# A change to a kernel

A Trainium2 kernel in Tile for eight cores. Each change is traced through the code before it is run; then its result is given, and at the end why.

## The inputs

From the reference program:

~~~python
D_MODEL = 1024
BATCH = 1
SEQ = 1024
DEPTH = 2
N_MIXERS = 2
N_POOL_LAYERS = (DEPTH + 1) // 2
N_MLSTM_LAYERS = DEPTH // 2
POOL_WINDOWS = (2, 4, 8, 16)
N_POOL_GROUPS = len(POOL_WINDOWS)
POOL_GROUP_DIM = D_MODEL // N_POOL_GROUPS
N_HEADS = 4
DV = D_MODEL // N_HEADS
DQK = DV // 2
CHUNK = 64
QK_W = N_HEADS * DQK
V_W = N_HEADS * DV
MLSTM_IN_W = 2 * QK_W + 2 * V_W + 2 * N_HEADS
D_FF = int(math.ceil(8 * D_MODEL / 3 / 256) * 256)
EPS = 1e-6
kernel_name = "hybrid_pool_mlstm_swiglu_trunk"
_drawn_inputs = setup_float32
def setup_float32(seed: int = 0) -> dict:
    key = jax.random.key(0)
    ks = jax.random.split(key, 16)
    f32 = jnp.float32
    nrm = lambda k, shape, s: jax.random.normal(k, shape, f32) * s
    fgate_bias = jnp.linspace(3.0, 6.0, N_HEADS, dtype=f32)
    gate_bias = jnp.concatenate([
        nrm(ks[6], (N_MLSTM_LAYERS, N_HEADS), 0.1),
        fgate_bias[None, :] + nrm(ks[7], (N_MLSTM_LAYERS, N_HEADS), 0.1)], axis=-1)
    return {
        "x": nrm(ks[0], (BATCH, SEQ, D_MODEL), 1.0),
        "pool_norm": 1.0 + nrm(ks[1], (N_POOL_LAYERS, D_MODEL), 0.02),
        "pool_w": nrm(ks[2], (N_POOL_LAYERS, N_POOL_GROUPS, POOL_GROUP_DIM, POOL_GROUP_DIM), POOL_GROUP_DIM ** -0.5),
        "pool_scale": 0.5 + nrm(ks[3], (N_POOL_LAYERS, D_MODEL), 0.05),
        "mlstm_norm": 1.0 + nrm(ks[4], (N_MLSTM_LAYERS, D_MODEL), 0.02),
        "mlstm_w_in": nrm(ks[5], (N_MLSTM_LAYERS, D_MODEL, MLSTM_IN_W), D_MODEL ** -0.5),
        "mlstm_gate_bias": gate_bias,
        "mlstm_head_norm": 1.0 + nrm(ks[8], (N_MLSTM_LAYERS, V_W), 0.02),
        "mlstm_w_out": nrm(ks[9], (N_MLSTM_LAYERS, V_W, D_MODEL), V_W ** -0.5),
        "ffn_norm": 1.0 + nrm(ks[10], (DEPTH, D_MODEL), 0.02),
        "ffn_w_in": nrm(ks[11], (DEPTH, D_MODEL, 2 * D_FF), D_MODEL ** -0.5),
        "ffn_w_out": nrm(ks[12], (DEPTH, D_FF, D_MODEL), D_FF ** -0.5),
        "final_norm": 1.0 + nrm(ks[13], (D_MODEL,), 0.02),
    }
def setup_float32(seed=0):
    import zlib
    import numpy as np
    out = dict(_drawn_inputs(seed))
    spreads = {}
    factors = {'pool_norm': 4.416, 'mlstm_norm': 3.206, 'mlstm_head_norm': 6.903, 'final_norm': 2.741}
    for name, (base, spread) in spreads.items():
        noise = np.random.default_rng([zlib.crc32(name.encode()), seed]).standard_normal(out[name].shape)
        drawn = base * np.exp(spread * noise) if base else spread * noise
        out[name] = __import__('jax').numpy.asarray(drawn.astype(out[name].dtype))
    for name, factor in factors.items():
        out[name] = (out[name] * factor).astype(out[name].dtype)
    return out
def setup_inputs():
    return {k: jnp.asarray(v).astype(jnp.bfloat16) for k, v in setup_float32(0).items()}
~~~

## The kernel

This version passes the check below. Parts that the changes do not touch are left out, as marked.

~~~python
import numpy as np
import ml_dtypes
import concourse.bass as bass
from concourse import mybir
from concourse.libnrt import (
    PhysicalAddress,
    get_dma_mask_from_physical,
    logical_to_physical_core_id,
)
F32 = mybir.dt.float32
BF16 = mybir.dt.bfloat16
ACTF = mybir.ActivationFunctionType
# ... lines 13 to 15 left out
D = 1024
KB = 8
T = 256
DFF = 2816
FH = DFF // 2
NF = FH // 128
# ... lines 22 to 33 left out
def _band_tables():
    band = np.zeros((4, 128, 4, 144), np.float32)
    band1 = np.zeros((128, 4, 128), np.float32)
# ... lines 37 to 66 left out
def kernel(tc, ins, outs):
# ... lines 68 to 71 left out
    pr = pid // 2
# ... lines 73 to 80 left out
    band1_d = nc.inline_tensor(band1_np.astype(bft).reshape(128, 4 * 128), name="bandd")
# ... lines 82 to 86 left out
    with ExitStack() as es:
        es.enter_context(tc.manual_schedule(engines={mybir.EngineType.PE, mybir.EngineType.Activation, mybir.EngineType.DVE}))
        const = es.enter_context(tc.tile_pool(name="const", bufs=1))
        wpool = es.enter_context(tc.tile_pool(name="wts", bufs=1))
        act_p = es.enter_context(tc.tile_pool(name="acts", bufs=1))
        work = es.enter_context(tc.tile_pool(name="work", bufs=3))
        ps = es.enter_context(tc.tile_pool(name="psum", bufs=1, space=bass.MemoryType.PSUM))
        def bank(dt=F32):
            return ps.tile([128, 512 if dt == F32 else 1024], dt, name="bank", tag="bank", bufs=8)
        SYNC = mybir.DependencyInfo(mybir.DependencyClass.Sync, mybir.DependencyReason.DATA)
        x = ins["x"]
        identb = const.tile([128, 128], BF16, name="identb")
        xh = act_p.tile([16, D], BF16, name="xh", tag="vt")
        xb = act_p.tile([128, 2, D], BF16, name="xb", tag="og")
# ... lines 101 to 126 stand in the diff
            depth = depth_now[0]
            inst = nc.sync.dma_start(dst, src)
            if len(loads) >= depth:
                tc.add_manual_dep(inst.ins, loads[-depth].ins.name, SYNC, reason="few loads in flight")
            loads.append(inst)
        w_in = ins["ffn_w_in"]
        w_out = ins["ffn_w_out"]
        wi = [[None] * 4 for _ in range(2)]
        wo = [[None] * 4 for _ in range(2)]
        def load_ffn(l, small_loads=None):
            for c, (b0, nb) in enumerate(CHUNKS):
                n = nb * 128
                tg = wpool.tile([128, KB, n], BF16, name=f"wg{l}{c}", tag=f"wg{c}")
                tu = wpool.tile([128, KB, n], BF16, name=f"wu{l}{c}", tag=f"wu{c}")
                for kh in range(2):
                    for t_, off in ((tg, 0), (tu, DFF)):
                        src = w_in[l, :, bass.ds(par * FH + (off + b0 * 128), n)].rearrange("(kb p) n -> p kb n", p=128)
# ... lines 144 to 147 left out
            for c, (b0, nb) in enumerate(CHUNKS):
                t_ = wpool.tile([128, nb, D], BF16, name=f"wo{l}{c}", tag=f"wo{c}")
# ... lines 150 to 154 left out
        wm = ins["mlstm_w_in"]
        wgt = wpool.tile([128, KB, 4], BF16, name="wgt")
        tabs = const.tile([128, 3, 128], F32, name="tabs")
        tri, maskbig, identf = tabs[:, 0, :], tabs[:, 1, :], tabs[:, 2, :]
        gb = const.tile([128, 4], BF16, name="gb")
        coef = const.tile([128, 16], F32, name="coef")
        gfin = const.tile([128, D], BF16, name="gfin")
        def cols(off, n):
            return wm[0, :, bass.ds(off, n)].rearrange("(kb p) n -> p kb n", p=128)
        def small_loads():
            nc.sync.dma_start(tabs[:], tab_d[:, :].rearrange("p (a t) -> p a t", a=3))
            nc.sync.dma_start(gb[:, 0:2], ins["mlstm_gate_bias"][0, bass.ds(par * 2, 2)].partition_broadcast(128))
# ... lines 167 to 173 stand in the diff
        wv, wog = wvo[:, :, 0:512], wvo[:, :, 512:1024]
        wmo = wpool.tile([128, 4, D], BF16, name="wmo")
        nc.sync.dma_start(wgt[:, :, 0:2], cols(par * 2 + 3072, 2))
        nc.sync.dma_start(wgt[:, :, 2:4], cols(par * 2 + 3076, 2))
        for kh in range(2):
            ks = slice(kh * 4, kh * 4 + 4)
# ... lines 180 to 182 left out
        for kh in range(2):
            ks = slice(kh * 4, kh * 4 + 4)
            wload(wog[:, ks], cols(par * 512 + 2048, 512)[:, ks])
        wmo_src = ins["mlstm_w_out"][0].rearrange("(b p) d -> p b d", p=128)
        for kh in range(2):
            wload(wmo[:, kh * 2 : kh * 2 + 2], wmo_src[:, kh * 2 : kh * 2 + 2])
        load_ffn(1)
        nc.sync.dma_start(gfin[:], ins["final_norm"][:].partition_broadcast(128))
        nc.scalar.preload_act_table_set(LNEXP)
        ones1 = const.tile([128, 128], BF16, name="ones1")
        nc.vector.memset(ones1[:], 1.0)
        wrm = const.tile([128, 512], BF16, name="wrm")
        nc.vector.memset(wrm[:], 0.0)
        ssq = const.tile([128, 4], F32, name="ssq")
        nc.vector.memset(ssq[:], 1.0)
        epsb = const.tile([128, 1], F32, name="epsb")
        nc.vector.memset(epsb[:], EPS)
        lneps = const.tile([128, 1], F32, name="lneps")
        nc.vector.memset(lneps[:], float(np.log(EPS)))
        ones_d = const.tile([128, 128], BF16, name="ones_d")
        nc.vector.memset(ones_d[:], 1.0 / D)
        ones_h = const.tile([128, 128], BF16, name="ones_h")
        nc.vector.memset(ones_h[:], 1.0 / 256)
        onesf = const.tile([128, 128], F32, name="onesf")
        nc.vector.memset(onesf[:], 1.0)
        zer = const.tile([128, 128], F32, name="zer")
        nc.vector.memset(zer[:], 0.0)
        def keep_warm(n):
# ... lines 211 to 217 stand in the diff
        rs = const.tile([128, 4], F32, name="rs")
        def ssq_split(src, np_, c):
            nc.scalar.activation(junk[0][0:np_, :], src[:, 0:512], ACTF.Square, accum_out=ssq[0:np_, c : c + 1])
            nc.vector.scalar_tensor_tensor(
                junk[1][0:np_, :], src[:, 512:D], 1.0, src[:, 512:D], op0=ALU.mult, op1=ALU.mult, accum_out=ssv[0:np_, c : c + 1]
            )
        def rstd_small(dst, src):
            nc.scalar.activation(dst, src, ACTF.Ln, scale=1.0 / D, bias=epsb[:])
            nc.scalar.activation(dst, dst, ACTF.Exp, scale=-0.5)
        def transposes(b):
            xp = bank(BF16)
# ... lines 229 to 277 stand in the diff
            nc.scalar.activation(sq, src, ACTF.Square)
            return sq
        def norm_mm(sqp, sqs, n0, n1):
            n = n1 - n0
            for jj in range(n):
                nc.tensor.matmul(sqp, lhsT=ones_d[:], rhs=sqs[:, jj, :], start=n0 + jj == 0, stop=n0 + jj == KB - 1)
        def rstd(sqp, n):
            rb = work.tile([128, n], F32, name="rb", tag=f"rb{n}", bufs=2)
            nc.scalar.activation(rb[:], sqp, ACTF.Ln, bias=epsb[:])
            nc.scalar.activation(rb[:], rb[:], ACTF.Exp, scale=-0.5)
            return rb
        def scale_h(xn, gv, rb, hs):
            for j in range(KB):
# ... lines 291 to 318 stand in the diff
                norm_mm(sqp[:, 0:128], r[dq], dq * 4, dq * 4 + 4)
            rb = rstd(sqp[:, 0:128], 128)
            scale_h(xn, gv, rb, HS[hf])
        xn0 = act_p.tile([128, KB, T], BF16, name="xn0", tag="xn")
        a0 = act_p.tile([128, NF, T], BF16, name="a0", tag="ffa")
        fblk = [(c, i) for c, (b0, nb) in enumerate(CHUNKS) for i in range(nb)]
        def ffn0_mm(gus, fs, hs, by_k):
            order = [(f, half, k) for f in fs for half in range(2) for k in range(KB)]
            if by_k:
                order = [(f, half, k) for k in range(KB) for f in fs for half in range(2)]
            n = hs.stop - hs.start
            for f, half, k in order:
                c, i = fblk[f]
                nc.tensor.matmul(
# ... lines 333 to 339 stand in the diff
        def ffn0_act(gu, f):
# ... lines 341 to 362 stand in the diff
        rcv = act_p.tile([128, 3, 520], BF16, name="rcv")
        scv = act_p.tile([128, 3, 4], F32, name="scv")
        def pair_send(cc, pieces):
            for arm in tc.SwitchCoreId([POOL], n=128):
                dst = arm.pa.phys ^ 1
                assert dst == logical_to_physical_core_id(arm.logical ^ 1, 0, trn_type="TRN2")
# ... lines 369 to 375 left out
        def quad_send(cc, src, dst, sem):
            for arm in tc.SwitchCoreId([POOL], n=128):
# ... lines 378 to 386 left out
                for k in range(3):
                    pa, _ = _bounce(arm.pa.phys, dsts[k])
                    transfers.append(
                        bass.RemoteDMATransfer(
                            dma_engine_mask=masks[k],
                            srcs=[src],
                            dsts=[bass.Dst(dst[:, k, :], rid=pa.rid, pnc=pa.pnc, write_sem=sem.sem)],
# ... lines 394 to 399 left out
        def out_half(mm, hf, hook1=None, hook2=None):
            hs = HS[hf]
            for dq in range(2):
                op = bank()
                for jj in range(4):
                    if dq == 1 and jj == 0 and hook1:
                        hook1()
                    if dq == 1 and jj == 2 and hook2:
                        hook2()
                    mm(dq * 4 + jj, op[:, jj * 128 : (jj + 1) * 128], hs)
                nc.scalar.copy(sb[:, hf, dq, :], op[:])
                hq = hT[:, dq * 4 : dq * 4 + 4, hs]
                nc.vector.tensor_tensor(hq, hq, op[:].rearrange("p (j t) -> p j t", j=4), op=ALU.add)
        def send_half(cc, rv, hf, sems):
            inc = pair_send(cc, [(rv[:, hf, dq, :], sb[:, hf, dq, :], sems[hf * 2 + dq]) for dq in range(2)])
            for dq in range(2):
                cc.wait_inc(sems[hf * 2 + dq], inc, acquire=[rv[:, hf, dq, :]])
        def recv_half(rv, hf):
            hs = HS[hf]
            r = []
            for dq in range(2):
                hq = hT[:, dq * 4 : dq * 4 + 4, hs]
                nc.vector.tensor_tensor(hq, hq, rv[:, hf, dq, :].rearrange("p (j t) -> p j t", j=4), op=ALU.add)
                r.append(square(hq, 4))
# ... lines 424 to 433 stand in the diff
            nc.scalar.preload_act_table_set(LNEXP)
            def mm_ffn0(j, o, hs):
                for c, (b0, nb) in enumerate(CHUNKS):
                    for i in range(nb):
                        f = b0 + i
                        nc.tensor.matmul(
                            o, lhsT=wo[0][c][:, i, j * 128 : (j + 1) * 128], rhs=a0[:, f, hs], start=f == 0, stop=f == NF - 1
                        )
            xm = act_p.tile([128, KB, T], BF16, name="xm", tag="xn")
            st = {}
            out_half(mm_ffn0, 0)
            send_half(cc, rv0, 0, cc.sems[0:4])
            out_half(
                mm_ffn0,
                1,
                lambda: st.update(r=recv_half(rv0, 0)),
                lambda: norm_half(st["r"], 0, xm, g_ml),
            )
            send_half(cc, rv0, 1, cc.sems[0:4])
# ... lines 453 to 458 left out
            qT = act_p.tile([128, 2, T], BF16, name="qT")
# ... lines 460 to 503 left out
            def proj_k(tb):
                o = proj_T(wk, 2, HS[tb])
                nc.vector.tensor_copy(kT[:, :, HS[tb]], o)
            def proj_q(tb):
                o = proj_T(wq, 2, HS[tb])
                nc.scalar.activation(qT[:, :, HS[tb]], o, ACTF.Copy, scale=float(128**-0.5))
            def gate_ln(tb):
                nc.scalar.activation(og[:, tb], og[:, tb], ACTF.Ln, bias=1.0)
                nc.scalar.activation(og[:, tb], og[:, tb], ACTF.Exp, scale=-1.0)
            def gate_hn(tb):
                for b in range(4):
                    nc.vector.tensor_scalar(og[:, tb, b, :], og[:, tb, b, :], hn[:, b : b + 1], None, op0=ALU.mult)
            def proj_o(tb):
                o = proj_T(wog, 4, HS[tb])
                nc.scalar.activation(og[:, tb], o, ACTF.Exp, scale=-1.0)
                gate_ln(tb)
                gate_hn(tb)
            gates_v(0)
            r1 = recv_half(rv0, 1)
            proj_k(0)
            cums(0)
# ... lines 525 to 530 stand in the diff
            cums(1)
            bcasts(1)
            sc = act_p.tile([128, 4], F32, name="sc")
            nc.vector.tensor_copy(sc[:, 2:4], Ml[:, :, T - 1])
            nc.vector.tensor_copy(sc[:, 0:2], Bb[:, :, T - 1])
            quad_send(cc, sc[:], scv[:], cc.sems[8])
            nam = work.tile([128, 2], F32, name="nam", bufs=1)
            nc.vector.tensor_scalar(nam[:], sc[:, 2:4], -1.0, None, op0=ALU.mult)
            wst = work.tile([128, 2, 2], F32, name="wst", bufs=1)
            for h in range(2):
                nc.scalar.activation(wst[:, :, h], atok[:, :, h], ACTF.Exp, bias=nam[:, h : h + 1])
            kw = act_p.tile([128, 2, 2, 128], BF16, name="kw", tag="kw")
            ktp = bank(BF16)
            for tb in range(2):
                for h in range(2):
                    i = tb * 2 + h
                    nc.tensor.transpose(ktp[:, i * 128 : (i + 1) * 128], kT[:, h, HS[tb]], identb[:])
            proj_q(1)
            op1 = proj_T(wog, 4, HS[1])
# ... lines 550 to 575 left out
            quad_send(cc, msg[:], rcv[:], cc.sems[9])
# ... lines 577 to 579 left out
            e4 = work.tile([128, 2, 4], F32, name="e4", bufs=1)
            pr4 = work.tile([128, 2, 4, 3], F32, name="pr4", bufs=1)
            nc.vector.tensor_tensor(
                pr4[:],
                coef[:, 0:12].rearrange("p (a b) -> p a b", a=4).unsqueeze(1).to_broadcast([128, 2, 4, 3]),
                btot.unsqueeze(2).to_broadcast([128, 2, 4, 3]),
                op=ALU.mult,
            )
            nc.vector.tensor_reduce(e4[:], pr4[:], axis=AX.X, op=ALU.add)
            nc.vector.tensor_tensor(e4[:, :, 0:3], e4[:, :, 0:3], amax, op=ALU.add)
            nc.vector.tensor_tensor(e4[:], e4[:], coef[:, 12:16].unsqueeze(1).to_broadcast([128, 2, 4]), op=ALU.add)
            mprev = work.tile([128, 2], F32, name="mprev", bufs=1)
            nc.vector.tensor_reduce(mprev[:], e4[:], axis=AX.X, op=ALU.max)
            nc.vector.tensor_tensor(e4[:], e4[:], mprev[:].unsqueeze(2).to_broadcast([128, 2, 4]), op=ALU.subtract)
            cf = work.tile([128, 2, 4], F32, name="cf", bufs=1)
            nc.scalar.activation(cf[:], e4[:], ACTF.Exp)
            dn = work.tile([128, 2, T], F32, name="dn", bufs=1)
            dp = work.tile([128, 2, T], F32, name="dp", bufs=1)
# ... lines 598 to 604 stand in the diff
            Ss = [bank(), bank()]
            def decay(hf):
                hs = HS[hf]
                for h in range(2):
                    nc.vector.tensor_scalar(dn[:, h, hs], Ml[:, h, hs], mprev[:, h : h + 1], 0.0, op0=ALU.subtract, op1=ALU.min)
                nc.scalar.activation(cM[:, :, hs], dn[:, :, hs], ACTF.Exp)
                for h in range(2):
                    nc.vector.tensor_scalar(dp[:, h, hs], Ml[:, h, hs], mprev[:, h : h + 1], 0.0, op0=ALU.subtract, op1=ALU.max)
                nc.scalar.activation(inter[:, :, hs], dp[:, :, hs], ACTF.Exp, scale=-1.0)
                nc.vector.tensor_tensor(qS[:, :, hs], qT[:, :, hs], cM[:, :, hs], op=ALU.mult)
                S = Ss[hf]
                nb = hf + 1
                for h in range(2):
# ... lines 618 to 624 stand in the diff
                else:
                    nc.vector.tensor_tensor(P0[:].rearrange("p h t -> p (h t)"), Ss[0][:, 0:256], A0[:].rearrange("p h t -> p (h t)"), op=ALU.mult)
            def emax(hf):
                hs = HS[hf]
# ... lines 629 to 644 stand in the diff
                for h in range(2):
                    ps_ = [P1[:, h, 0, :], P1[:, h, 1, :]] if hf else [P0[:, h, :]]
                    for dv in range(2):
                        o = num[:, (h * 2 + dv) * 128 : (h * 2 + dv + 1) * 128]
                        for tb, p_ in enumerate(ps_):
                            nc.tensor.matmul(
                                o, lhsT=vt[:, tb, h * 256 + dv * 128 : h * 256 + (dv + 1) * 128], rhs=p_, start=h + dv + tb == 0, stop=False, skip_group_check=True
                            )
# ... lines 653 to 671 stand in the diff
                sqn = work.tile([128, 512], BF16, name="sqn", tag="sq", bufs=4)
                nc.scalar.activation(sqn[:], num[:], ACTF.Square)
                d2 = work.tile([128, 256], F32, name="d2", tag="d2", bufs=2)
                nc.scalar.activation(d2[:], den[:, 0:256], ACTF.Square, scale=float(EPS**0.5))
                for h in range(2):
                    for dv in range(2):
                        i = h * 2 + dv
                        nc.tensor.matmul(
                            den[:, 256 + h * 128 : 384 + h * 128], lhsT=ones_h[:], rhs=sqn[:, i * 128 : (i + 1) * 128], start=dv == 0, stop=dv == 1, skip_group_check=True
                        )
                return d2
            nos = [work.tile([128, 512], F32, name=f"no{i}", tag=("no", "dn")[i], bufs=1) for i in range(2)]
            def post_b(hf, num, den, d2):
                dv2 = d2[:].rearrange("p (h t) -> p h t", h=2)
                nc.vector.tensor_tensor(dv2, dv2, em[:, :, HS[hf]], op=ALU.max)
                nc.vector.tensor_tensor(d2[:], d2[:], den[:, 256:512], op=ALU.add)
                nc.scalar.activation(d2[:], d2[:], ACTF.Ln)
                nc.scalar.activation(d2[:], d2[:], ACTF.Exp, scale=-0.5)
                nc.vector.tensor_tensor(nos[hf][:], num[:], og[:, hf].rearrange("p b t -> p (b t)"), op=ALU.mult)
            def post_c(hf, d2):
                nc.vector.tensor_tensor(
                    gT[:, :, HS[hf]].rearrange("p (h v) t -> p h v t", h=2),
                    nos[hf][:].rearrange("p (h v t) -> p h v t", h=2, v=2),
                    d2[:].rearrange("p (h t) -> p h t", h=2).unsqueeze(2).to_broadcast([128, 2, 2, 128]),
# ... lines 696 to 723 stand in the diff
                gu = bank()
                n = min(2, NF - f0)
                for k in range(KB):
                    for f in range(f0, f0 + n):
                        c, i = fblk[f]
                        for half in range(2):
                            o = gu[:, half * 256 + (f - f0) * 128 : half * 256 + (f - f0 + 1) * 128]
                            nc.tensor.matmul(
                                o,
                                lhsT=wi[1][c][half][:, k, i * 128 : (i + 1) * 128],
                                rhs=xn1[:, k, HS[tb]],
                                start=k == 0 and half == 0 and f == f0,
                                stop=k == KB - 1,
                                skip_group_check=True,
                            )
                return gu, n
            def in_act(tb, f0, gu, n):
                sg = work.tile([128, T], F32, name="sg", tag="sg", bufs=2)
                nc.scalar.activation(sg[:, 0 : n * 128], gu[:, 0 : n * 128], ACTF.Silu)
                v = lambda ap: ap.rearrange("p (a t) -> p a t", a=n)
                nc.vector.tensor_tensor(a1[:, f0 : f0 + n, HS[tb]], v(gu[:, 256 : 256 + n * 128]), v(sg[:, 0 : n * 128]), op=ALU.mult)
            g0 = in_mm(0, 0)
            gate_hn(1)
            post_b(1, *nd1, d21)
            post_c(1, d21)
# ... lines 749 to 760 stand in the diff
        def out_mm(tb, half):
            fo = bank()
            hs = slice(half * 512, (half + 1) * 512)
            for jj in range(4):
                nc.tensor.matmul(
                    fo[:, jj * 128 : (jj + 1) * 128], lhsT=hb[:, half * 4 + jj, HS[tb]], rhs=identb[:], start=jj == 0, stop=False, skip_group_check=True
                )
            for f, (c, i) in enumerate(fblk):
                nc.tensor.matmul(
                    fo[:], lhsT=a1[:, f, HS[tb]], rhs=wo[1][c][:, i, hs], start=False, stop=f == NF - 1, skip_group_check=True
                )
            nc.scalar.copy(fsb[:, tb, hs], fo[:])
            return fo
        def own(t_, p_, *idx):
            return t_[(slice(64 * p_, 64 * p_ + 64),) + idx]
        def fsend(cc, tb, sems):
            pieces = []
            for half in range(2):
                hs = slice(half * 512, (half + 1) * 512)
                pieces.append((lambda p_, hs=hs: own(frv, 1 - p_, tb, hs), lambda p_, hs=hs: own(fsb, 1 - p_, tb, hs), sems[half]))
            inc = pair_send(cc, pieces)
            for half in range(2):
                cc.wait_inc(sems[half], inc, acquire=[frv[:, tb, half * 512 : (half + 1) * 512]])
# ... lines 784 to 789 left out
        def fnorm(tb):
# ... lines 791 to 795 left out
            nc.scalar.activation(yo[:, 640:D], fin[tb][:, 640:D], ACTF.Copy, scale=fs)
            return yo
        def gather(cc, tb, yo, sems):
            for arm in tc.SwitchCoreId([POOL], n=512):
# ... lines 800 to 806 left out
                cc.remote_dma(
                    own(gat, r % 2, r // 2, tb, slice(0, D)), own(yo, r % 2, slice(0, D)), remote_sem=sems[r // 2], pid=pa.pnc, routing_id=pa.rid, dma_engine_mask=m
                )
                if r == 0:
                    for s in range(4):
                        cc.wait_inc(sems[s], 16, acquire=[gat[:, s, tb, :]])
            for s in range(4):
# ... lines 814 to 829 stand in the diff
                g_ = in_mm(1, f0)
                if n_ in (1, 2):
                    fadd(0, n_ - 1, fo[n_ - 1])
                in_act(1, f0, *g_)
            nc.scalar.preload_act_table_set(LNEXP)
            yo = fnorm(0)
            gather(cc, 0, yo, cc.sems[4:8])
            fo = [out_mm(1, half) for half in range(2)]
            fsend(cc, 1, cc.sems[2:4])
            for half in range(2):
                fadd(1, half, fo[half])
            yo = fnorm(1)
            gather(cc, 1, yo, cc.sems[8:12])
~~~

## The check

Each version is built for the chip and then run in the instruction-level simulator with its race detector on. The run must end, and the outputs must be finite and agree with the reference within bounds. A version can fail by a data race, a semaphore race, a deadlock, NaN or inf, wrong values, a read of memory that it has not written, or a refusal by the build. The simulator fills memory that was never written with NaN and refuses most reads of bytes that still belong to an earlier tile. Tile gives a tile its slot at its first write; tiles of one tag take their slots in the order in which the code first writes them, while other ready work may be reordered; a deadlock over slots is found when the kernel is built.

## Change 1, to the kernel above

~~~diff
--- before.py
+++ after.py
@@ -101,26 +101,28 @@
         band = act_p.tile([128, 4, 144], BF16, name="band", tag="gT")
         band1 = act_p.tile([128, 4, 128], BF16, name="band1", tag="kw")
         bandh = const.tile([16, 4, 16], BF16, name="bandh")
-        vrow = const.tile([44, 128], BF16, name="vrow")
+        vrow = const.tile([36, 128], BF16, name="vrow")
         pw = wpool.tile([128, 4, 2, 256], BF16, name="pw", tag="pw")
-        vsrc = (("pool_norm", 0, 8), ("pool_scale", 0, 8), ("ffn_norm", 0, 8), ("mlstm_norm", 0, 8), ("ffn_norm", 1, 8), ("mlstm_head_norm", 0, 4))
+        vsrc = (("pool_norm", 0, 8), ("ffn_norm", 0, 8), ("mlstm_norm", 0, 8), ("ffn_norm", 1, 8), ("mlstm_head_norm", 0, 4))
         def vload(eng, i):
             nm, li, n = vsrc[i]
             eng.dma_start(vrow[i * 8 : i * 8 + n, :], ins[nm][li, :].rearrange("(r c) -> r c", c=128))
         pws = ins["pool_w"][0].rearrange("g (cb p) d -> p g cb d", p=128)
+        pws_ = act_p.tile([128, 4, 2, 256], BF16, name="pws", tag="fin")
+        sbc = act_p.tile([128, D], BF16, name="sbc", tag="fsb")
         nc.sync.dma_start(xb[:, 0, :], x[0, bass.ds(pr * T, 128), :])
         nc.scalar.dma_start(xh[:], x[0, bass.ds((pr * T + (D - 16)) % D, 16), :])
+        nc.sync.dma_start(xb[:, 1, :], x[0, bass.ds(pr * T + 128, 128), :])
         nc.scalar.dma_start(identb[:], ident_d[:, :])
+        vload(nc.sync, 0)
         nc.scalar.dma_start(band[:], band_d[bass.ds(pr, 1), :, :].rearrange("o s (g t) -> s (o g) t", g=4))
-        vload(nc.sync, 0)
-        vload(nc.sync, 1)
         nc.sync.dma_start(bandh[:], halo_d[bass.ds(pr, 1), :, :].rearrange("o s (g t) -> s (o g) t", g=4))
-        nc.sync.dma_start(xb[:, 1, :], x[0, bass.ds(pr * T + 128, 128), :])
-        for i in range(2, 6):
+        for i in range(1, 5):
             vload(nc.sync, i)
+        nc.sync.dma_start(band1[:], band1_d[:, :].rearrange("s (g t) -> s g t", g=4))
+        nc.sync.dma_start(sbc[:], ins["pool_scale"][0, :].partition_broadcast(128))
         for i in range(2):
             nc.sync.dma_start(pw[:, i * 2 : i * 2 + 2], pws[:, i * 2 : i * 2 + 2])
-        nc.sync.dma_start(band1[:], band1_d[:, :].rearrange("s (g t) -> s g t", g=4))
         loads = []
         depth_now = [4]
         def wload(dst, src):
@@ -167,7 +169,7 @@
             nc.sync.dma_start(gb[:, 2:4], ins["mlstm_gate_bias"][0, bass.ds(par * 2 + 4, 2)].partition_broadcast(128))
             nc.sync.dma_start(coef[:], coef_d[bass.ds(pr, 1), :].flatten().partition_broadcast(128))
         load_ffn(0, small_loads)
-        depth_now[0] = 2
+        depth_now[0] = 3
         wk = wpool.tile([128, KB, 256], BF16, name="wk")
         wq = wpool.tile([128, KB, 256], BF16, name="wq")
         wvo = wpool.tile([128, KB, 1024], BF16, name="wvo", tag="wvo")
@@ -211,7 +213,7 @@
             wps = bank()
             for _ in range(n):
                 nc.tensor.matmul(wps[:], lhsT=ones1[:], rhs=wrm[:], start=True, stop=True)
-        keep_warm(9)
+        keep_warm(14)
         junk = [act_p.tile([128, 512], BF16, name=f"junk{i}", tag=("yo", "yo1")[i]) for i in range(2)]
         ssv = const.tile([128, 4], F32, name="ssv")
         nc.vector.memset(ssv[:], 1.0)
@@ -229,49 +231,43 @@
             for j in range(KB):
                 nc.tensor.transpose(xp[:, j * 128 : (j + 1) * 128], xb[:, b, j * 128 : (j + 1) * 128], identb[:])
             return xp
+        vps = bank(BF16)
+        nc.tensor.transpose(vps[:, 0:36], vrow[:], identb[0:36, 0:36])
+        keep_warm(6)
         ssq_split(xb[:, 0, :], 128, 0)
         ssq_split(xh[:], 16, 1)
-        nc.vector.tensor_tensor(ssq[:, 0:2], ssq[:, 0:2], ssv[:, 0:2], op=ALU.add)
-        rstd_small(rs[:, 0:2], ssq[:, 0:2])
-        xps = [transposes(0)]
-        keep_warm(5)
-        vec = const.tile([128, 44], F32, name="vec")
-        g_pool, s_pool, g_ml, g_f = vec[:, 0:8], vec[:, 8:16], vec[:, 24:32], (vec[:, 16:24], vec[:, 32:40])
-        hn = vec[:, 40:44]
+        ssq_split(xb[:, 1, :], 128, 2)
+        nc.vector.tensor_tensor(ssq[:, 0:3], ssq[:, 0:3], ssv[:, 0:3], op=ALU.add)
+        rstd_small(rs[:, 0:3], ssq[:, 0:3])
+        vec = const.tile([128, 36], F32, name="vec")
+        g_pool, g_ml, g_f = vec[:, 0:8], vec[:, 16:24], (vec[:, 8:16], vec[:, 24:32])
+        hn = vec[:, 32:36]
+        nc.vector.tensor_copy(vec[:], vps[:, 0:36])
         bs0 = act_p.tile([128, 4, 144], BF16, name="bs0", tag="qI")
         bs1 = const.tile([128, 4, 128], BF16, name="bs1")
         bsh = const.tile([16, 4, 16], BF16, name="bsh")
         nc.vector.tensor_scalar(bs0[:], band[:], rs[:, 0:1], None, op0=ALU.mult)
         nc.vector.tensor_scalar(bsh[:], bandh[:], rs[0:16, 1:2], None, op0=ALU.mult)
-        xT = act_p.tile([128, KB, T], BF16, name="xT", tag="fin")
+        nc.vector.tensor_scalar(bs1[:], band1[:], rs[:, 2:3], None, op0=ALU.mult)
         HS = (slice(0, 128), slice(128, 256))
         ALLT = slice(0, T)
-        def xT_copy(b):
-            nc.scalar.copy(xT[:, :, HS[b]], xps[b][:].rearrange("p (j t) -> p j t", j=KB))
         hT = act_p.tile([128, KB, T], F32, name="hT")
         pooled = act_p.tile([128, KB, T], BF16, name="pooled", tag="sb")
-        def pool_band(hf):
-            hs = HS[hf]
-            pps = [bank(), bank()]
-            for q in range(2):
-                for jj in range(4):
-                    j = q * 4 + jj
-                    g = j // 2
-                    o = pps[q][:, jj * 128 : (jj + 1) * 128]
-                    js = slice(j * 128, (j + 1) * 128)
-                    bsd = bs1[:, g, :] if hf else bs0[:, g, 0:128]
-                    nc.tensor.matmul(o, lhsT=xb[:, hf, js], rhs=bsd, start=True, stop=False, skip_group_check=True)
-                    if hf:
-                        nc.tensor.matmul(o[:, 0:16], lhsT=xb[:, 0, js], rhs=bs0[:, g, 128:144], start=False, stop=True, skip_group_check=True)
-                    else:
-                        nc.tensor.matmul(o[:, 0:16], lhsT=xh[:, js], rhs=bsh[:, g, :], start=False, stop=True, skip_group_check=True)
-            if hf == 0:
-                vps = bank(BF16)
-                nc.tensor.transpose(vps[:, 0:44], vrow[:], identb[0:44, 0:44])
-                nc.vector.tensor_copy(vec[:], vps[:, 0:44])
-            for jj in range(4):
-                nc.scalar.activation(pooled[:, jj, hs], pps[0][:, jj * 128 : (jj + 1) * 128], ACTF.Copy, scale=g_pool[:, jj : jj + 1])
-                nc.vector.tensor_scalar(pooled[:, 4 + jj, hs], pps[1][:, jj * 128 : (jj + 1) * 128], g_pool[:, 4 + jj : 5 + jj], None, op0=ALU.mult)
+        def pool_band(g):
+            pp = bank()
+            for cb in range(2):
+                j = g * 2 + cb
+                o = pp[:, cb * T : (cb + 1) * T]
+                js = slice(j * 128, (j + 1) * 128)
+                nc.tensor.matmul(o[:, 0:144], lhsT=xb[:, 0, js], rhs=bs0[:, g, :], start=True, stop=False, skip_group_check=True)
+                nc.tensor.matmul(o[:, 128:256], lhsT=xb[:, 1, js], rhs=bs1[:, g, :], start=False, stop=False, skip_group_check=True)
+                nc.tensor.matmul(o[:, 0:16], lhsT=xh[:, js], rhs=bsh[:, g, :], start=False, stop=True, skip_group_check=True)
+            for cb in range(2):
+                j = g * 2 + cb
+                if g % 2:
+                    nc.vector.tensor_scalar(pooled[:, j, :], pp[:, cb * T : (cb + 1) * T], g_pool[:, j : j + 1], None, op0=ALU.mult)
+                else:
+                    nc.scalar.activation(pooled[:, j, :], pp[:, cb * T : (cb + 1) * T], ACTF.Copy, scale=g_pool[:, j : j + 1])
         def square(src, n):
             sq = work.tile([128, 512], BF16, name="sq", tag="sq", bufs=4)
             sq = sq[:].rearrange("p (j t) -> p j t", j=n)
@@ -291,28 +287,31 @@
                 nc.vector.scalar_tensor_tensor(
                     xn[:, j, hs], hT[:, j, hs], gv[:, j : j + 1], rb[:], op0=ALU.mult, op1=ALU.mult
                 )
-        def pool_mix(hf):
-            hs = HS[hf]
-            r = []
-            for q in range(2):
-                yp = bank()
-                for jj in range(4):
-                    g, db = q * 2 + jj // 2, jj % 2
-                    for cb in range(2):
-                        nc.tensor.matmul(
-                            yp[:, jj * 128 : (jj + 1) * 128],
-                            lhsT=pw[:, g, cb, db * 128 : (db + 1) * 128],
-                            rhs=pooled[:, g * 2 + cb, hs],
-                            start=cb == 0,
-                            stop=cb == 1,
-                        )
-                for jj in range(4):
-                    j = q * 4 + jj
-                    nc.vector.scalar_tensor_tensor(
-                        hT[:, j, hs], yp[:, jj * 128 : (jj + 1) * 128], s_pool[:, j : j + 1], xT[:, j, hs], op0=ALU.mult, op1=ALU.add
+        sqs = []
+        def pool_mix(g):
+            yp = bank()
+            for db in range(2):
+                j = g * 2 + db
+                o = yp[:, db * T : (db + 1) * T]
+                for cb in range(2):
+                    nc.tensor.matmul(
+                        o, lhsT=pws_[:, g, cb, db * 128 : (db + 1) * 128], rhs=pooled[:, g * 2 + cb, :], start=cb == 0, stop=False, skip_group_check=True
                     )
-                r.append(square(hT[:, q * 4 : q * 4 + 4, hs], 4))
-            return r
+                for b in range(2):
+                    nc.tensor.matmul(
+                        o[:, HS[b]], lhsT=xb[:, b, j * 128 : (j + 1) * 128], rhs=identb[:], start=False, stop=b == 1, skip_group_check=True
+                    )
+            hq = hT[:, g * 2 : g * 2 + 2, :]
+            yv = yp[:].rearrange("p (j t) -> p j t", j=2)
+            sq = work.tile([128, 512], BF16, name="sq", tag="sq", bufs=4)
+            sqv = sq[:].rearrange("p (j t) -> p j t", j=2)
+            if g % 2 == 0:
+                nc.vector.tensor_copy(hq, yv)
+                nc.vector.tensor_tensor(sqv, hq, hq, op=ALU.mult)
+            else:
+                nc.scalar.copy(hq, yv)
+                nc.scalar.activation(sqv, yv, ACTF.Square)
+            sqs.append(sqv)
         def norm_half(r, hf, xn, gv):
             sqp = bank()
             for dq in range(2):
@@ -333,7 +332,7 @@
                     gus[f][:, half * T + hs.start : half * T + hs.stop],
                     lhsT=wi[0][c][half][:, k, i * 128 : (i + 1) * 128],
                     rhs=xn0[:, k, hs],
-                    start=k == 0 and half == 0 if by_k else k == 0,
+                    start=k == 0 and (half == 0 or not by_k),
                     stop=k == KB - 1,
                     skip_group_check=True,
                 )
@@ -341,22 +340,22 @@
             sg = work.tile([128, T], F32, name="sg", tag="sg", bufs=2)
             nc.scalar.activation(sg[:], gu[:, 0:T], ACTF.Silu)
             nc.vector.tensor_tensor(a0[:, f, :], gu[:, T : 2 * T], sg[:], op=ALU.mult)
-        xT_copy(0)
-        pool_band(0)
-        ssq_split(xb[:, 1, :], 128, 2)
-        nc.vector.tensor_tensor(ssq[:, 2:3], ssq[:, 2:3], ssv[:, 2:3], op=ALU.add)
-        rstd_small(rs[:, 2:3], ssq[:, 2:3])
-        nc.vector.tensor_scalar(bs1[:], band1[:], rs[:, 2:3], None, op0=ALU.mult)
-        ra = pool_mix(0)
-        xps.append(transposes(1))
-        pool_band(1)
-        norm_half(ra, 0, xn0, g_f[0])
-        xT_copy(1)
-        gus = {f: bank() for f in range(5)}
-        ffn0_mm(gus, (0, 1), HS[0], True)
-        rb_ = pool_mix(1)
-        ffn0_mm(gus, (2, 3, 4), HS[0], False)
-        norm_half(rb_, 1, xn0, g_f[0])
+        for g in range(4):
+            nc.vector.tensor_tensor(
+                pws_[:, g], pw[:, g], sbc[:, g * 256 : (g + 1) * 256].unsqueeze(1).to_broadcast([128, 2, 256]), op=ALU.mult
+            )
+            pool_band(g)
+            if g:
+                pool_mix(g - 1)
+        pool_mix(3)
+        keep_warm(3)
+        sqp0 = bank()
+        for g in range(4):
+            norm_mm(sqp0[:, 0:T], sqs[g], g * 2, g * 2 + 2)
+        keep_warm(4)
+        rb0 = rstd(sqp0[:, 0:T], T)
+        scale_h(xn0, g_f[0], rb0, ALLT)
+        gus = {}
         sb = act_p.tile([128, 2, 2, 512], BF16, name="sb", tag="sb")
         rv0 = act_p.tile([128, 2, 2, 512], BF16, name="rv0", tag="rv0")
         rv1 = act_p.tile([128, 2, 2, 512], BF16, name="rv1", tag="rv1")
@@ -424,10 +423,12 @@
             return r
         shared = [rv0[:], rv1[:], rcv[:], scv[:]]
         with tc.collective(replica_groups=GROUPS, shared_outs=shared, sems=10, alternate_barrier_sems=True) as cc:
-            ffn0_mm(gus, (0, 1, 2, 3, 4), HS[1], False)
-            for f in range(5):
+            for f in range(2):
+                gus[f] = bank()
+            ffn0_mm(gus, (0, 1), ALLT, True)
+            for f in range(2):
                 ffn0_act(gus[f], f)
-            for f in range(5, NF):
+            for f in range(2, NF):
                 gus[f] = bank()
                 ffn0_mm(gus, (f,), ALLT, False)
                 ffn0_act(gus[f], f)
@@ -525,6 +526,8 @@
             proj_q(0)
             bcasts(0)
             norm_half(r1, 1, xm, g_ml)
+            frv = act_p.tile([128, 2, D], BF16, name="frv", tag="rv0")
+            nc.vector.memset(frv[:], 0.0)
             proj_o(0)
             gates_v(1)
             proj_k(1)
@@ -598,7 +601,7 @@
             cM = act_p.tile([128, 2, T], BF16, name="cM")
             inter = act_p.tile([128, 2, T], BF16, name="inter")
             em = work.tile([128, 2, T], F32, name="em", bufs=1)
-            qI = act_p.tile([128, 2, T], BF16, name="qI", tag="qI")
+            qI = act_p.tile([128, 2, 3, T], BF16, name="qI", tag="qI")
             qS = act_p.tile([128, 2, T], BF16, name="qS")
             P0 = act_p.tile([128, 2, 128], BF16, name="P0")
             P1 = act_p.tile([128, 2, 2, 128], BF16, name="P1")
@@ -618,7 +621,6 @@
                     for tb in range(nb):
                         i = h * nb + tb
                         nc.tensor.matmul(S[:, i * 128 : (i + 1) * 128], lhsT=kT[:, h, HS[tb]], rhs=qS[:, h, hs], start=True, stop=True)
-                nc.vector.tensor_tensor(qI[:, :, hs], qT[:, :, hs], inter[:, :, hs], op=ALU.mult)
             def weigh(hf):
                 if hf:
                     nc.vector.tensor_tensor(P1[:].rearrange("p h b t -> p (h b t)"), Ss[1][:], A1[:].rearrange("p h b t -> p (h b t)"), op=ALU.mult)
@@ -629,16 +631,17 @@
                 for h in range(2):
                     nc.vector.scalar_tensor_tensor(em[:, h, hs], Ml[:, h, hs], mprev[:, h : h + 1], Bb[:, h, hs], op0=ALU.max, op1=ALU.add)
                 nc.scalar.activation(em[:, :, hs], em[:, :, hs], ACTF.Exp, bias=lneps[:], scale=-2.0)
-            cacc = work.tile([128, 514], F32, name="cacc", bufs=1)
-            cpv = act_p.tile([128, 514], BF16, name="cpv")
-            hv = [slice(h * 257, h * 257 + 257) for h in range(2)]
+            def scale_q(hf):
+                for h in range(2):
+                    for k in range(3):
+                        nc.vector.scalar_tensor_tensor(
+                            qI[:, h, k, HS[hf]], qT[:, h, HS[hf]], cf[:, h, k : k + 1], inter[:, h, HS[hf]], op0=ALU.mult, op1=ALU.mult
+                        )
             decay(0)
-            for h in range(2):
-                nc.scalar.activation(cacc[:, hv[h]], rcv[:, 0, hv[h]], ACTF.Copy, scale=cf[:, h, 0:1])
             weigh(0)
-            for h in range(2):
-                nc.vector.scalar_tensor_tensor(cacc[:, hv[h]], rcv[:, 1, hv[h]], cf[:, h, 1:2], cacc[:, hv[h]], op0=ALU.mult, op1=ALU.add)
-                nc.vector.scalar_tensor_tensor(cpv[:, hv[h]], rcv[:, 2, hv[h]], cf[:, h, 2:3], cacc[:, hv[h]], op0=ALU.mult, op1=ALU.add)
+            scale_q(0)
+            emax(0)
+            decay(1)
             def numden(hf):
                 hs = HS[hf]
                 num, den = bank(), bank()
@@ -653,19 +656,20 @@
                     for tb, p_ in enumerate(ps_):
                         nc.tensor.matmul(den[:, h * 128 : (h + 1) * 128], lhsT=ones1[:], rhs=p_, start=h + tb == 0, stop=False, skip_group_check=True)
                 for h in range(2):
-                    for dv in range(2):
-                        o = num[:, (h * 2 + dv) * 128 : (h * 2 + dv + 1) * 128]
+                    for k in range(3):
+                        for dv in range(2):
+                            o = num[:, (h * 2 + dv) * 128 : (h * 2 + dv + 1) * 128]
+                            nc.tensor.matmul(
+                                o, lhsT=rcv[:, k, h * 257 + dv * 128 : h * 257 + (dv + 1) * 128], rhs=qI[:, h, k, hs], start=False, stop=k == 2, skip_group_check=True
+                            )
                         nc.tensor.matmul(
-                            o, lhsT=cpv[:, h * 257 + dv * 128 : h * 257 + (dv + 1) * 128], rhs=qI[:, h, hs], start=False, stop=True, skip_group_check=True
+                            den[:, h * 128 : (h + 1) * 128],
+                            lhsT=rcv[:, k, h * 257 + 256 : h * 257 + 257].to_broadcast([128, 128]),
+                            rhs=qI[:, h, k, hs],
+                            start=False,
+                            stop=k == 2,
+                            skip_group_check=True,
                         )
-                    nc.tensor.matmul(
-                        den[:, h * 128 : (h + 1) * 128],
-                        lhsT=cpv[:, h * 257 + 256 : h * 257 + 257].to_broadcast([128, 128]),
-                        rhs=qI[:, h, hs],
-                        start=False,
-                        stop=True,
-                        skip_group_check=True,
-                    )
                 return num, den
             gT = act_p.tile([128, 4, T], BF16, name="gT", tag="gT")
             def post_a(hf, num, den):
@@ -696,28 +700,28 @@
                     op=ALU.mult,
                 )
             nd0 = numden(0)
-            emax(0)
             keep_warm(3)
             d20 = post_a(0, *nd0)
-            decay(1)
+            keep_warm(8)
             post_b(0, *nd0, d20)
             weigh(1)
             post_c(0, d20)
-            keep_warm(6)
             def mm_ml(j, o, hs):
                 for b in range(4):
                     nc.tensor.matmul(o, lhsT=wmo[:, b, j * 128 : (j + 1) * 128], rhs=gT[:, b, hs], start=b == 0, stop=b == 3)
             xn1 = act_p.tile([128, KB, T], BF16, name="xn1", tag="xn")
             out_half(mm_ml, 0)
             send_half(cc, rv1, 0, cc.sems[4:8])
+            scale_q(1)
             nd1 = numden(1)
-            gate_ln(1)
             d21 = post_a(1, *nd1)
-            emax(1)
             r0 = recv_half(rv1, 0)
-            keep_warm(4)
+            keep_warm(3)
             norm_half(r0, 0, xn1, g_f[1])
             keep_warm(3)
+            gate_ln(1)
+            emax(1)
+            hb = wpool.tile([128, KB, T], BF16, name="hb", tag="pw")
             FS = list(range(0, NF, 2))
             a1 = act_p.tile([128, NF, T], BF16, name="a1", tag="ffa")
             def in_mm(tb, f0):
@@ -749,12 +753,10 @@
             g1 = in_mm(0, 2)
             out_half(mm_ml, 1)
             send_half(cc, rv1, 1, cc.sems[4:8])
+            nc.scalar.activation(hb[:, :, HS[0]], hT[:, :, HS[0]], ACTF.Copy, scale=0.5)
             in_act(0, 0, *g0)
             in_act(0, 2, *g1)
         gat = wpool.tile([128, 4, 2, D], BF16, name="gat", tag="wvo")
-        frv = act_p.tile([128, 2, D], BF16, name="frv", tag="rv0")
-        nc.vector.memset(frv[:], 0.0)
-        hb = act_p.tile([128, KB, T], BF16, name="hb", tag="rv1")
         fsb = act_p.tile([128, 2, D], BF16, name="fsb", tag="fsb")
         fin = [act_p.tile([128, D], F32, name=f"fin{i}", tag=("fin", "fin1")[i]) for i in range(2)]
         fss = work.tile([128, 4], F32, name="fss", bufs=1)
@@ -814,16 +816,15 @@
                 eng = nc.sync if s % 2 == 0 else nc.sync
                 eng.dma_start(out[0, (s * 2 + tb) * 128 : (s * 2 + tb + 1) * 128, :], gat[:, s, tb, :], cond=pid == 0)
         with tc.collective(replica_groups=GROUPS, shared_outs=[frv[:], gat[:]], sems=12, alternate_barrier_sems=True) as cc:
-            g2, g3 = in_mm(0, 4), in_mm(0, 6)
+            g2, g3, g4 = in_mm(0, 4), in_mm(0, 6), in_mm(0, 8)
             nc.scalar.preload_act_table_set(LNEXP)
             r1 = recv_half(rv1, 1)
             norm_half(r1, 1, xn1, g_f[1])
             in_act(0, 4, *g2)
             in_act(0, 6, *g3)
-            for f0 in FS[4:]:
-                in_act(0, f0, *in_mm(0, f0))
-                hs = HS[(f0 - 8) // 2]
-                nc.scalar.activation(hb[:, :, hs], hT[:, :, hs], ACTF.Copy, scale=0.5)
+            in_act(0, 8, *g4)
+            in_act(0, 10, *in_mm(0, 10))
+            nc.scalar.activation(hb[:, :, HS[1]], hT[:, :, HS[1]], ACTF.Copy, scale=0.5)
             fo = [out_mm(0, half) for half in range(2)]
             fsend(cc, 0, cc.sems[0:2])
             for n_, f0 in enumerate(FS):
~~~

### Trace

1. Hunks in order.
 - Loads: `vrow` becomes 36 rows, `pool_scale` leaves `vsrc`, and `pws_` (tag `fin`) and `sbc` (tag `fsb`) are new. DMAs are reordered.
 - `depth_now` goes from 2 to 3; `keep_warm` counts change.
 - Pool prologue: one norm pass over `ssq[:, 0:3]`, an early `vps` transpose, `xT` removed.
 - `pool_band(g)` and `pool_mix(g)` now work per group over 256 tokens, one PSUM bank each, with `sqs` of tag `sq`.
 - The norm becomes 256 wide (`rb256`); `ffn0_mm` gets a rewritten `start`.
 - The FFN0 banks are made inside the collective.
 - `frv` (tag `rv0`) and its memset move into the first collective.
 - `qI` becomes `[128,2,3,T]`; `cacc` and `cpv` go; `numden` reads `rcv` directly.
 - `decay(1)`, `emax`, `gate_ln(1)` move; `hb` moves to wpool tag `pw`.
 - The second collective issues `g4` early.

2. Vectors. Rows go to i*8: pool 0:8, ffn0 8:16, mlstm 16:24, ffn1 24:32, head 32:36. The slices `g_pool`, `g_ml = vec[:, 16:24]`, `g_f = (8:16, 24:32)` and `hn = 32:36` match. `vload(nc.sync, 0)` plus `range(1, 5)` fill all 36 rows. The transpose takes [36,128] with `identb[0:36, 0:36]` into 36 bf16 columns, an even count at unit step, which lands each element in place. `vec` is copied before `pool_band(0)` reads `g_pool`.

3. Norm of x. Are the three statistics ready? `ssq_split` writes columns 0, 1 (16 rows) and 2; the rest of column 1 holds the memset 1.0 in both `ssq` and `ssv`. `bs0`, `bsh` and `bs1` use `rs[:, 0:1]`, `rs[0:16, 1:2]` and `rs[:, 2:3]`, all after `rstd_small`. Nothing is unwritten.

4. `pool_band`, g=0, cb=0: columns 0:144 with `start=True` clear the bank's bits and set 0:144. Columns 128:256 without start then add on 128:144 and overwrite 144:256. Columns 0:16 add the halo. Does cb=1's `start=True` destroy cb=0? It clears bits, not data, and cb=0 receives no more matmuls; the Trainium skill's PSUM page says exactly that. g=1 through g=3 repeat in fresh banks. The bank is read by ACT for even g and DVE for odd g, never by both.

5. `pool_mix(g)`: `pws_[:, g]` is [128,2,256], and `sbc` is broadcast over cb, so column d gets scale g*256+d, which equals scaling the output. Cb=0 starts, cb=1 adds, then `lhsT=xb[:, b, j...]` with `identb` adds the residual transposed into `o[:, HS[b]]`. The db=1 start clears only finished bits. For g=0 and g=2 DVE copies to `hq` and squares it; for g=1 and g=3 ACT does both. `hT` is written for all j in 0..7, and `xT` has no remaining reader.

6. Slots. `sqs` holds four tiles of tag `sq`, and `bufs=4`; all are read by `norm_mm` before a fifth is written. `pws_` is 4096 bytes, as is `fin[0]`; `sbc` is 2048 in a 4096 slot. Their last reads precede `fin` and `fsb` by far. `xb` now lives to `pool_mix(3)`; `og` is written after. `kw` follows `band1`'s last read into `bs1`. No wait cycle arises there.

7. `sqp0`: start only at g=0, jj=0, stop at index 7. `rb` is [128,256], matching `hs=ALLT`. In `ffn0_mm`, by_k true starts at k=0, half=0; half=1 finds clear bits and overwrites. By_k false starts at k=0 of each half, after the previous half is complete. Each f has its own bank, and `gus` entries exist before use: 0 and 1, then 2 to 10.

8. Space. `qI`'s slot grows from 1152 (`bs0`) to 3072 bytes, +1920. `rb256` adds 2×1024 = 2048. Gone are `cacc` 2056 and `cpv` 1028, so net growth is about 0.9 KB. Several tiles stand in omitted lines, so the total cannot be formed; the growth is small.

9. `frv`. Could the memset hit bytes still wanted? Both frames are 4096 bytes. `r1 = recv_half(rv0, 1)` is rv0's last printed read and is ahead of the memset in code; half 0 was read earlier. The partner's rv0 writes are behind `cc.wait_inc(..., acquire=[rv[:, hf, dq, :]])`, so none is outstanding. Remote writes into `frv` start only in `fsend` of the second collective, which lists `frv` in `shared_outs`. Whether the first collective's end touches `rv0` as a shared output is not printed; `rv1` is read by `recv_half(rv1, 1)` after that end, so the end is not what finishes those tiles' use.

10. `scale_q`: qI = qT·cf_k·inter with `cf[:, h, k : k + 1]` as an fp32 pointer scalar. Summing rcv_k against it over k=0..2 equals the old combined state. PE now reads `rcv` columns up to 513 of 520, and the old `hv` slices read the same columns of the same three slots, so these bytes were filled. cf is computed from `scv` and precedes `scale_q(0)`. The wait on semaphore 9 lies in omitted lines.

11. `numden` banks: `num` starts once at h+dv+tb==0, and the rest overwrite or add by bits. The 12 `rcv` matmuls on `num` and 6 on `den` all have `start=False`, landing on set bits. `post_a`'s start on `den` columns 256 up comes after `den` 0:256 is finished.

12. Order. DVE runs decay(0), weigh(0), scale_q(0), emax(0), decay(1); PE runs S0, S1, then numden(0). weigh(0) needs only S0, so no loop. weigh(1) precedes numden(1), as does `scale_q(1)`. `no1` shares `dn`, whose last reads are in decay(1), before post_b(1). `gate_ln(1)` precedes `gate_hn(1)`, and `emax(1)` precedes `post_b(1)`.

13. `hb`: 4096 bytes in `pw`, whose last reader was `pws_` at g=3. The HS[0] copy follows `recv_half(rv1, 0)`, and HS[1] follows `recv_half(rv1, 1)`; `out_mm` comes later. f0 values 4, 6, 8, 10 are all covered. Three held input banks plus `sqp` plus the bank of `in_mm(0, 10)` stay under eight.

14. No printed line leads to a failure. The riskiest new access is the `frv` memset on rv0's bytes inside the first collective, closed by `r1 = recv_half(rv0, 1)` before it; a hidden hold on shared outputs or a tight SBUF total are the remaining doubts. The forecast is a pass.

Verdict before the run: it passes the check (chance of passing: 80 in 100).

### Result

The version passed the check.

## Why change 1 passed

A near version deadlocked:

~~~text
concourse.bass_interp.DeadlockException: Deadlock detected!
Tile junk1_271 (needed by I-285, InstTensorScalarPtr from kernel.py::222) is waiting for a slot of tag 'yo1' of pool 'acts' (bufs=1); all of that tag's slots are held by sbc_126.
Tile wg10_200 (needed by I-202, InstDMACopy from kernel.py::129) is waiting for a slot of tag 'wg0' of pool 'wts' (bufs=1); all of that tag's slots are held by wg00_147.
If the tiles on a line above must be live at the same time, raise bufs= for their tag or give some of them another tag.
Core 0, ins I-203, InstDMACopy from kernel.py::129 deadlocked waiting for instruction I-202, InstDMACopy from kernel.py::129 to start in instruction I-203
[cut]
~~~

From that version to this one (the hunks that bear on the fault; 3 others are left out):

~~~diff
--- before.py
+++ after.py
@@ -102,12 +102,13 @@
         band1 = act_p.tile([128, 4, 128], BF16, name="band1", tag="kw")
         bandh = const.tile([16, 4, 16], BF16, name="bandh")
-        vrow = const.tile([44, 128], BF16, name="vrow")
+        vrow = const.tile([36, 128], BF16, name="vrow")
         pw = wpool.tile([128, 4, 2, 256], BF16, name="pw", tag="pw")
-        vsrc = (("pool_norm", 0, 8), ("pool_norm", 0, 8), ("ffn_norm", 0, 8), ("mlstm_norm", 0, 8), ("ffn_norm", 1, 8), ("mlstm_head_norm", 0, 4))
+        vsrc = (("pool_norm", 0, 8), ("ffn_norm", 0, 8), ("mlstm_norm", 0, 8), ("ffn_norm", 1, 8), ("mlstm_head_norm", 0, 4))
         def vload(eng, i):
             nm, li, n = vsrc[i]
             eng.dma_start(vrow[i * 8 : i * 8 + n, :], ins[nm][li, :].rearrange("(r c) -> r c", c=128))
         pws = ins["pool_w"][0].rearrange("g (cb p) d -> p g cb d", p=128)
-        sbc = act_p.tile([128, D], BF16, name="sbc", tag="yo1")
+        pws_ = act_p.tile([128, 4, 2, 256], BF16, name="pws", tag="fin")
+        sbc = act_p.tile([128, D], BF16, name="sbc", tag="fsb")
         nc.sync.dma_start(xb[:, 0, :], x[0, bass.ds(pr * T, 128), :])
         nc.scalar.dma_start(xh[:], x[0, bass.ds((pr * T + (D - 16)) % D, 16), :])
@@ -249,5 +250,4 @@
         nc.vector.tensor_scalar(bsh[:], bandh[:], rs[0:16, 1:2], None, op0=ALU.mult)
         nc.vector.tensor_scalar(bs1[:], band1[:], rs[:, 2:3], None, op0=ALU.mult)
-        pws_ = wpool.tile([128, 4, 2, 256], BF16, name="pws", tag="wmo")
         HS = (slice(0, 128), slice(128, 256))
         ALLT = slice(0, T)
~~~

The easiest place to break is the slot of `sbc`. Its DMA stands before `ssq_split`, and its readers, `pws_[:, g], pw[:, g], sbc[...]` with `op=ALU.mult`, come later on the vector engine, whose order the code fixes in `manual_schedule`. A tile that takes its slot next must therefore not have a first write that those reads wait behind. `tag="fsb"` ensures it: `fsb` is first written in `out_mm`, in the second collective. Likewise `pws_` under `fin` is last read in `pool_mix(3)`, and `fin` is a tile of the final stage.

The near version gave `sbc` the tag `yo1`, which `junk[1]` also uses. The message names this: `junk1_271`, needed by I-285, waits for the one slot held by `sbc_126`. I-285 is the vector half of `ssq_split`, and the reads that would free `sbc` queue behind it: a cycle. The `wg10_200` line is likely knock-on, since `wg00_147` is freed only by FFN0.

The near version also put `pws_` under `wmo`, after the `wmo` load in code. That likely forms another cycle (`wmo` is read only in `mm_ml`), but the printed part of the message does not name it.

The rule, one slot held until the last read on an in-order engine, rests on the code and the message.

The trace in hindsight. Step 6 decided it: `sbc` and `pws_` are last read "far" before `fsb` and `fin` are written. It did not say why the neighbouring `yo1` slot would have failed, and step 14 ranked the `frv` memset as riskiest instead. Recounted: 4096 bytes for `pws_` and `fin[0]`, 3072 − 1152 = 1920, 1920 + 2048 − 3084 = 884 bytes for `qI`, `rb256`, `cacc` and `cpv`, 12 and 6 `rcv` matmuls. Steps 8 and 10 leaned on left-out lines (space total, semaphore 9), and step 9 left open what the end of the collective does. The pass settles those doubts for the build and simulator; a chip run is not shown.

To carry over. When a loaded tile borrows the tag of another tile in a one-slot pool, check that its last reader does not wait behind the other tile's first write, in an engine's fixed order, as with `yo1`, or through the data flow; with `fsb`, which the scalar engine writes, the data flow puts the reader first.
